# A change to a kernel

A Trainium2 kernel in raw Bass. Each change is traced through the code before it is run; then its result is given, and at the end why.

## The inputs

From the reference program:

~~~python
D_MODEL = 1024
BATCH = 1
SEQ = 512
DEPTH = 1
GRID_W = 64
CTX_LEN = 256
D_MIX = D_MODEL
SSD_WIDTH = D_MIX // 2
SSD_HEADDIM = 64
SSD_HEADS = SSD_WIDTH // SSD_HEADDIM
SSD_GROUPS = 2
HEADS_PER_GROUP = SSD_HEADS // SSD_GROUPS
SSD_STATE = 128
SSD_CONV = 3
SSD_CHUNK = 128
XBC_WIDTH = SSD_WIDTH + 2 * SSD_GROUPS * SSD_STATE
FNET_WIDTH = D_MIX // 4
FNET_GROUPS = 4
FNET_GDIM = FNET_WIDTH // FNET_GROUPS
POOL_WINDOWS = (2, 4, 8, 16)
POOL_WIDTH = D_MIX // 4
POOL_GDIM = POOL_WIDTH // len(POOL_WINDOWS)
D_FF = 256 * ((8 * D_MODEL // 3 + 255) // 256)
FFN_CONV = 3
OFF_Z = 0
OFF_XBC = OFF_Z + SSD_WIDTH
OFF_DT = OFF_XBC + XBC_WIDTH
OFF_FNET = OFF_DT + 2 * SSD_HEADS
OFF_POOL = OFF_FNET + FNET_WIDTH
N_IN = OFF_POOL + POOL_WIDTH
ALPHA = (2.0 * DEPTH) ** 0.25
BETA = (8.0 * DEPTH) ** -0.25
EPS = 1e-6
DEPTH_2 = 2
BLOCK = 128
WINDOW = 128
ROPE_BASE = 10000.0
N_MOD = 6
D_FF_2 = 4 * D_MODEL
A_HEADS = 4
A_HEAD_DIM = D_MODEL // 8
A_GATES = 4 * A_HEADS
def setup_inputs(seed=0):
    out = dict(first_inputs(seed))
    for name, value in second_inputs(seed + 1).items():
        if name != "x":
            out[name + "_2"] = value
    return out
def setup_inputs(seed=0):
    import zlib
    import numpy as np
    out = dict(_drawn_inputs(seed))
    spreads = {}
    factors = {'ctx': 8.0,
     'c_ctx': 8.0,
     'b_ada': 3.841,
     'ssd_conv_b': 8.0,
     'ssd_d': 8.0,
     'ssd_norm_w': 4.563,
     'pool_scale': 7.954,
     'ffn_conv_b': 8.0,
     'norm1_g_2': 3.568,
     'mlstm_norm_g_2': 8.0,
     'swa_q_norm_g_2': 8.0,
     'swa_k_norm_g_2': 8.0,
     'swa_sink_2': 8.0,
     'c_q_norm_g_2': 8.0,
     'c_k_norm_g_2': 8.0}
    for name, (base, spread) in spreads.items():
        noise = np.random.default_rng([zlib.crc32(name.encode()), seed]).standard_normal(out[name].shape)
        drawn = base * np.exp(spread * noise) if base else spread * noise
        out[name] = __import__('jax').numpy.asarray(drawn.astype(out[name].dtype))
    for name, factor in factors.items():
        out[name] = (out[name] * factor).astype(out[name].dtype)
    return out
~~~

## The kernel

This version passes the check below. Parts that the changes do not touch are left out, as marked.

~~~python
from contextlib import ExitStack
from itertools import zip_longest
import numpy as np
import concourse.bass as bass
from concourse import mybir
F32 = mybir.dt.float32
F32R = mybir.dt.float32r
ALU = mybir.AluOpType
ACT = mybir.ActivationFunctionType
AX_X = mybir.AxisListType.X
P = 128
D = 1024
KT = D // P
LAT, CTX = 512, 256
TOK = LAT + CTX
CH = 128
NLAT, NCTX = LAT // CH, CTX // CH
NCH = NLAT + NCTX
BOTH = [(0, LAT), (LAT, CTX)]
ONLY_LAT = [(0, LAT)]
# ... lines 21 to 49 left out
    for n, half in ((ROT32, 32), (ROT64, 64)):
# ... lines 51 to 66 left out
    pos = np.arange(LAT)
# ... lines 68 to 83 left out
        self.sem, self.base = sem, 0
    def at(self, n):
        return self.base + n
    def close(self, n):
        self.base += n
class Order:
    def __init__(self, sem):
        self.sem, self.n = sem, 0
# ... lines 92 to 97 left out
def program(nc, w, out):
    ctx = ExitStack()
    with ctx:
        def sb(name, shape, scope=None, dtype=F32):
            return (scope or ctx).enter_context(nc.sbuf_tensor(name, shape, dtype))
# ... lines 103 to 106 left out
        xT = sb("xT", [P, KT, TOK])
# ... lines 108 to 121 left out
        ps = ctx.enter_context(nc.psum_tensor("ps", [P, 8, 512], F32))
        mixer, stage = ctx.enter_context(ExitStack()), ctx.enter_context(ExitStack())
        def own_memory(name):
            return sb("big" + name, [P, 24576], stage)
        hT, big = sb("hT0", [P, KT, TOK], mixer), own_memory("0")
        ident, ones, blk64 = mats[:, IDENT, :], mats[:, ONES, :], mats[:, BLK64, :]
# ... lines 128 to 131 left out
        mm_done = ctx.enter_context(nc.semaphore("mm_done"))
        loaded = tally("loaded")
        stored = tally("stored")
        mm_free = tally("mm_free")
        mm_free_v = tally("mm_free_v")
# ... lines 137 to 140 left out
        S = {}
        def named(*names):
            for n in names:
                if n not in S:
                    S[n] = tally(n)
            return {n: S[n] for n in names}
        stream = []
        signals = [0]
# ... lines 149 to 157 left out
        W = {}
# ... lines 159 to 166 left out
        DOWN_GROUPS = [(6 * g, min(6, FT - 6 * g)) for g in range(4)]
# ... lines 168 to 262 left out
        def turns(eng, count, period, body, peel=0):
# ... lines 264 to 275 left out
        def at(i, period, j):
            return j if i is None else i * period + j
# ... lines 278 to 298 left out
        def transpose_close(groups):
            tr_ready.close(len(groups))
            tr_free_v.close((len(groups) + 1) // 2)
            tr_free_a.close(len(groups) // 2)
# ... lines 303 to 421 left out
            def close(self):
                for names, n in ((("sum", "mean", "spread_m"), len(self.ranges) * self.centre),
                                 (("centered",), len(self.tiles) * self.centre),
                                 (("sq", "sq_used", "scaled", "out"), len(self.tiles)),
                                 (("std", "recip", "spread"), len(self.ranges)),
                                 (("hi", "lo"), len(self.tiles) * (self.split is not None))):
                    for name in names:
                        self.N[name].close(n)
# ... lines 430 to 457 left out
            def close(self):
                N["hi"].close(len(self.tiles))
                for name in ("lo", "lo_v"):
                    N[name].close(len(self.tiles) // 2)
# ... lines 462 to 467 left out
        def turn_wait(eng, t, v, i, per_turn):
            eng.wait_ge(t.sem, t.at(v) if i is None else i * per_turn + t.at(v))
        def ada_slab(pe, which, n, a, i=None, slabs=0, per_turn=0):
# ... lines 471 to 516 left out
                def _(sp):
                    load_slabs(sp, done[0] + NS)
                @block.tensor
                def _(pe):
                    def slab(i, j):
                        ada_slab(pe, which, slab0 + j, j, i, NS, NS)
                        if j or i is not None:
                            ada_tiles(pe, j - 1, i, NS)
                    turns(pe, count, NS, slab, 1)
                    ada_tiles(pe, count - 1)
                @block.scalar
                def _(act):
                    turns(act, count, NS, lambda i, j: ada_take(act, slab0 + j, j, i, NS, NS), 1)
                @block.vector
                def _(dve):
                    ada_finish(dve, lay, 0, count, bias_col, gain_cols)
            ada_close(count)
        def tile_of(buf, t, n, t0=0, width=None):
# ... lines 535 to 540 left out
        def units_stage(slab0, units, norm, narrow, bias_rows, cleared=(), ada=None,
# ... lines 542 to 589 left out
            with nc.Block() as block:
                @block.sync
                def _(sp):
                    if narrow is not None:
                        sp.dma_start(wnarrow[:, :, :], narrow.rearrange("(k p) n -> p k n", p=P))\
                          .then_inc(loaded.sem, 16)
                    load_slabs(sp, done[0] + NS)
                @block.tensor
                def _(pe):
# ... lines 599 to 609 left out
                    for r in range(2):
# ... lines 611 to 613 left out
                        for k in range(KT):
                            for u in mine:
# ... lines 616 to 620 left out
                                if k == KT - 1:
                                    ins.then_inc(mm_done, 1)
# ... lines 623 to 625 left out
                    for u, (n, x) in enumerate(flat):
# ... lines 627 to 639 left out
                        for k in range(KT):
                            if x[0] == "tile":
                                _, m, t0, nt, _, _ = x
                                ins = pe.matmul(ps[:, u % 4, 0:nt], slab[:, k, m * P:(m + 1) * P],
                                                hT[:, k, t0:t0 + nt], start=(k == 0), stop=(k == KT - 1))
                            else:
                                _, c, c0, nt, _, _ = x
                                ins = pe.matmul(ps[:, u % 4, 0:nt], hT[:, k, c * CH:(c + 1) * CH],
                                                slab[:, k, c0:c0 + nt], start=(k == 0), stop=(k == KT - 1))
                        ins.then_inc(mm_done, 1)
# ... lines 650 to 676 left out
                def _(pool):
                    for view, value in cleared:
                        pool.memset(view, value).then_inc(S["cleared"].sem, 1)
                @block.scalar
                def _(act):
# ... lines 682 to 686 left out
                    for u, (n, x) in enumerate(flat):
# ... lines 688 to 690 left out
                        act.wait_ge(mm_done, signals[slab_of(n)] + m + 1)
                        act.activation(x[4], ps[:, u % 4, 0:x[3]] if len(x[4].shape) == 2 else
                                       ps[:, u % 4, 0:x[3]].rearrange("p (h d) -> p h d", d=x[4].shape[2]),
                                       ACT.Copy, scale=x[5] or 1.0).then_inc(mm_free.sem, 1)
# ... lines 695 to 709 left out
            S["cleared"].close(len(cleared))
            if narrow is not None:
                loaded.close(16)
                S["narrow"].close(1)
# ... lines 714 to 720 stand in the diff
            history = []
            prev_w = None
            for items, reps in segments:
                seg = {"items": [], "reps": reps, "half0": half, "ns": len(items),
                       "sig": signals[items[0][1] + len(items)] - signals[items[0][1]]}
                kinds0 = dict(kinds)
                for it in items:
                    if it[0] == "ada":
                        seg["items"].append({"ada": it[1:]})
                        continue
# ... lines 731 to 740 stand in the diff
                    prev_w = x
                    seg["items"].append(x)
                seg["halves"] = half - seg["half0"]
                seg["kinds"] = {k: kinds[k] - kinds0[k] for k in kinds}
# ... lines 745 to 750 left out
                if reps > 1:
                    n_u = sum(len(x["units"]) for x in seg["items"] if "n" in x)
                    assert n_u % w_units == 0
                    history = history + [(k, v + seg["kinds"][k] * (reps - 1)) for k, v in history[-n_u:]]
                    prev_w = dict(prev_w, n=prev_w["n"] + seg["ns"] * (reps - 1))
# ... lines 756 to 764 left out
            def next_w(s, seg, pos, i):
# ... lines 766 to 768 left out
                first = next(x for x in seg["items"] if "n" in x)
                if i is not None:
                    return first, i + 1, seg
                if s + 1 < len(segs):
                    nxt = segs[s + 1]
                    return next(x for x in nxt["items"] if "n" in x), (None if nxt["reps"] == 1 else 0), nxt
                return None
# ... lines 776 to 787 stand in the diff
                def low(pool, x, i, seg, m):
                    turn_wait(pool, SW["w_hi"], x["half"] + m + 1, i, seg["halves"])
                    pool.tensor_tensor(w_lo[m][:, 0:x["kt"], :],
                                       ring[:, x["n"] % NS, 0:x["kt"], m * P:(m + 1) * P],
# ... lines 792 to 803 stand in the diff
                    def body(s, seg, i):
                        late = []
                        for x in seg["items"]:
                            if "ada" in x:
                                n, which, a = x["ada"]
                                ada_slab(pe, which, n, a, i, seg["ns"], seg["adas"])
                                late.append(a)
                                if len(late) > 2:
# ... lines 812 to 817 stand in the diff
                                if r == 0:
                                    turn_wait(pe, SW["w_lo"], x["half"] + m + 1, i, seg["halves"])
                                if un["reuses"] is not None:
                                    k_, v = un["reuses"]
                                    turn_wait(pe, F[k_], v + 1, i, seg["kinds"][k_])
                                for k in range(x["kt"]):
# ... lines 824 to 826 left out
                                    o = ps[:, un["bank"], 0:nt]
                                    pe.matmul(o, w_hi[m][:, k, :], h, start=(k == 0), stop=False)
                                    pe.matmul(o, w_hi[m][:, k, :], l, start=False, stop=False)
                                    ins = pe.matmul(o, w_lo[m][:, k, :], h, start=False, stop=(k == x["kt"] - 1))
# ... lines 831 to 836 stand in the diff
                        after_of["pe"](pe)
                @block.scalar
                def _(act):
                    x = next(x for x in segs[0]["items"] if "n" in x)
# ... lines 841 to 843 left out
                    def body(s, seg, i):
                        for pos, x in enumerate(seg["items"]):
# ... lines 846 to 848 left out
                            nxt = next_w(s, seg, pos, i)
                            for m in range(2):
                                if nxt is not None:
                                    high(act, *nxt, m)
# ... lines 853 to 858 stand in the diff
                @block.gpsimd
                def _(pool):
                    x = next(x for x in segs[0]["items"] if "n" in x)
                    for m in range(2):
# ... lines 863 to 899 left out
        COL = {}
# ... lines 901 to 926 left out
        COL["swa_q"] = sum(x.shape[0] for x in col_rows)
        COL["swa_k"] = COL["swa_q"] + 1
        n_rows = COL["swa_k"] + 1
        assert n_rows <= 768
# ... lines 931 to 937 stand in the diff
        for g in range(n_lots):
            n = min(P, n_rows - g * P)
            groups.append(([row_in[0:n, g, :]], cols[:, g * P:g * P + n]))
        for k in range(KT):
# ... lines 942 to 944 left out
        with nc.Block() as block:
            @block.sync
            def _(sp):
                n_loads = 0
                def load(dst, src):
                    nonlocal n_loads
                    sp.dma_start(dst, src).then_inc(loaded.sem, 16)
# ... lines 952 to 974 left out
            def _(dve):
                dve.wait_ge(loaded.sem, loaded.at(16 * n_small[0]))
                v_order.step(dve, dve.tensor_copy(d_in.rearrange("p (h q) -> p h q", h=2),
                                                  small[0:4, 0:2].unsqueeze(2).to_broadcast([4, 2, 64])))
                transpose_out(dve, groups, 0)
            @block.tensor
            def _(pe):
                pe.wait_ge(loaded.sem, loaded.at(16 * n_small[0]))
                pe.wait_ge(v_order.sem, 1)
                transpose_pe(pe, groups)
            @block.scalar
            def _(act):
                act.wait_ge(loaded.sem, loaded.at(16 * n_small[0]))
                a = rows[:, A_ROW:A_ROW + 16]
                a_order.step(act, act.activation(a, a, ACT.Exp))
                act.activation(a, a, ACT.Copy, scale=-1.0)
                transpose_out(act, groups, 1)
# ... lines 992 to 996 left out
            def _(dve):
                dve.memset(sil[:, :, :, :], 0.0).then_inc(S["cleared"].sem, 1)
            @block.scalar
            def _(act):
                act.wait_ge(S["cleared"].sem, S["cleared"].at(1))
                for n, (a, b) in enumerate((("c", "c_ctx"), ("c2", "c_ctx2"))):
                    act.activation(sil[:, n, :, 0], cols[:, COL[a]:COL[a] + 8], ACT.Silu)
                    act.activation(sil[:, n, :, 1], cols[:, COL[b]:COL[b] + 8], ACT.Silu)
# ... lines 1005 to 1025 left out
        units = []
# ... lines 1027 to 1094 left out
            def _(act):
                act.wait_ge(v_order.sem, dve_abs[0])
                act.activation(t_a, t_a, ACT.Exp, scale=-1.0).then_inc(S["exp_ln"].sem, 1)
                act.wait_ge(v_order.sem, dve_abs[1])
                act.activation(t_c, t_b, ACT.Ln).then_inc(S["exp_ln"].sem, 1)
# ... lines 1100 to 1104 left out
        seg = tmp[:, 3072:4096].rearrange("p (b h n) -> p b h n", b=2, h=4)
# ... lines 1106 to 1111 left out
        groups = []
# ... lines 1113 to 1118 left out
            def _(pe):
                transpose_pe(pe, groups)
            @block.vector
            def _(dve):
                transpose_out(dve, groups, 0)
            @block.scalar
            def _(act):
                transpose_out(act, groups, 1)
# ... lines 1127 to 1143 left out
            def _(dve):
                dve.wait_ge(S["cs"].sem, S["cs"].at(1))
                v_order.step(dve, dve.tensor_scalar(neg_cs, ps[:, 0, 0:n16], -1.0, None, ALU.mult))
                dve.tensor_tensor(decay, ps[:, 1, 0:n16], neg_cs, ALU.add).then_inc(S["log_decay"].sem, 1)
                dve.memset(tmp[:, 1024:2048], 0.0)
            @block.scalar
            def _(act):
                act.wait_ge(S["log_decay"].sem, S["log_decay"].at(1))
                act.activation(e_tot, ps[:, 1, 0:n16], ACT.Exp)
                act.activation(decay, decay, ACT.Exp)
                for q in range(2):
                    act.wait_ge(S["cb"].sem, S["cb"].at(4 * (q + 1)))
                    act.activation(tmp[:, q * 512:(q + 1) * 512], ps[:, 2 + q, :], ACT.Copy)
# ... lines 1157 to 1165 left out
        R = named("xdt", "bc", "seg", "lmat", "erow", "m", "cdec", "y", "y_out", "ds", "state")
        sig = lambda ins, n: ins.then_inc(R[n].sem, 1)
        wait = lambda eng, n, v: eng.wait_ge(R[n].sem, R[n].at(v))
# ... lines 1169 to 1299 left out
        R = named("zero", "silu", "y", "sq", "var", "std", "w12", "w12_out", "ftok", "ftok_out", "dft", "pooled", "pool")
        with nc.Block() as block:
            @block.gpsimd
            def _(pool):
                sig(pool.memset(small[:, :], 0.0), "zero")
                sig(pool.memset(sums, 0.0), "zero")
# ... lines 1306 to 1318 left out
            def _(act):
# ... lines 1320 to 1329 left out
                for t in range(2):
# ... lines 1331 to 1338 left out
                    act.activation(hT[:, 4 + t, 0:LAT], ps[:, 5, :], ACT.Copy).then_inc(mm_free.sem, 1)
# ... lines 1340 to 1348 left out
            def _(pe):
                for t in range(4):
                    wait(pe, "sq", t + 1)
                    sig(pe.matmul(ps[:, t // 2, :], ones, squares[:, t % 3, :], start=(t % 2 == 0),
                                  stop=(t % 2 == 1)), "var")
                pe.wait_ge(loaded.sem, loaded.at(16 * 11))
# ... lines 1355 to 1378 left out
            def _(dve):
# ... lines 1380 to 1385 left out
                dve.wait_ge(loaded.sem, loaded.at(16 * 11))
# ... lines 1387 to 1417 left out
        def add_gated(gate):
            lay = cur[0]
            def take(t, r, bank):
# ... lines 1421 to 1424 left out
            return take
        def alpha_x(dve):
            for k in range(KT):
                v_order.step(dve, dve.tensor_scalar(xT[:, k, 0:LAT], xT[:, k, 0:LAT], ALPHA, None, ALU.mult))
# ... lines 1429 to 1435 stand in the diff
                    return [sb(f"{name}_{what}_{p}", [P, tiles, n], scope, F32R) for p in ("hi", "lo")]
# ... lines 1437 to 1449 stand in the diff
        def ffn_parts(what, tiles, n):
            return [sb(f"ffn_{what}_{p}", [P, tiles, n], ffn, F32R) for p in ("hi", "lo")]
        h_parts = ffn_parts("h", KT, LAT)
        NW, SLOTS = 3, 12
        w_hi, w_lo = zip(*(ffn_parts(f"w{b}", KT, P) for b in range(NW)))
# ... lines 1455 to 1457 left out
        norm = modulated(1, True, xT, None, ONLY_LAT, (*h_parts, sums), post)
        R = named("alpha", "centre", "conv", "gelu", "prod", "a_hi", "a_lo", "drained")
# ... lines 1460 to 1464 left out
        w_units = [u for u in ffn_units if u[0] != "ada"]
# ... lines 1466 to 1483 left out
        wait = lambda eng, n, v: eng.wait_ge(R[n].sem, R[n].at(v))
        with nc.Block() as block:
            @block.sync
            def _(sp):
                load_slabs(sp, done[0] + NS)
            @block.tensor
            def _(pe):
# ... lines 1491 to 1493 left out
                first = ups[0:2]
                for k in range(KT):
                    norm.ready(pe, 0, k)
                    for v, (_, n, m, kt, _, _) in enumerate(first):
                        if k == 0:
                            pe.wait_ge(SW["w_lo"].sem, SW["w_lo"].at(v + 1))
# ... lines 1500 to 1503 left out
                        if k == KT - 1:
                            ins.then_inc(mm_done, 1)
                for u in ffn_units:
# ... lines 1507 to 1512 left out
                    kind, n, m, kt = u[0:4]
                    i = index_of[u]
                    pe.wait_ge(SW["w_lo"].sem, SW["w_lo"].at(i + 1))
                    if kind == "up":
                        v = up_no[u]
                        bank, hi, lo, k0 = v % 4, h_parts[0], h_parts[1], 0
                        if v >= 4:
                            wait(pe, "conv", v - 3)
                    else:
                        d, g = down_no[u], u[4]
                        bank, hi, lo, k0 = down_bank(d), a_hi, a_lo, DOWN_GROUPS[g][0] % SLOTS
# ... lines 1524 to 1536 left out
                    ins.then_inc(mm_done, 1)
# ... lines 1538 to 1540 left out
            def _(act):
# ... lines 1542 to 1546 left out
                                   ACT.Copy).then_inc(SW["w_hi"].sem, 1)
# ... lines 1548 to 1551 left out
                for u in ffn_units:
# ... lines 1553 to 1574 left out
                    if j is not None:
                        for m in range(2):
                            t = 2 * j + m
                            wait(act, "prod", t + 1)
                            if t >= SLOTS:
                                act.wait_ge(mm_done, group_end[t // 6 - 2])
                            sig(act.activation(a_hi[:, t % SLOTS, :], sum_tile(j, 0, m), ACT.Copy), "a_hi")
            @block.gpsimd
            def _(pool):
                def low(i):
                    _, n, m, kt = w_units[i][0:4]
                    pool.wait_ge(SW["w_hi"].sem, SW["w_hi"].at(i + 1))
                    pool.tensor_tensor(w_lo[i % NW][:, 0:kt, :], ring[:, n % NS, 0:kt, m * P:(m + 1) * P],
                                       w_hi[i % NW][:, 0:kt, :].bitcast(F32), ALU.subtract)\
                        .then_inc(SW["w_lo"].sem, 1)
# ... lines 1590 to 1609 left out
            def _(dve):
# ... lines 1611 to 1616 left out
                for u in w_units:
                    if u[0] == "down":
                        dve.wait_ge(mm_done, end_of(u))
# ... lines 1620 to 1626 left out
                    j, half = u[4], u[5]
                    v_at, first = v_order.n, up_no[u] - 1
                    for tap_no, tap in enumerate(TAPS):
                        dy, dx = tap // 3 - 1, tap % 3 - 1
                        y0, y1, x0, x1 = max(0, -dy), GRID_H - max(0, dy), max(0, -dx), GRID_W - max(0, dx)
                        for m in range(2):
                            tile = FT * half + 2 * j + m
                            o = on_grid(sum_tile(j, half, m))[:, y0:y1, x0:x1]
                            if tap_no == 0:
                                wait(dve, "centre", first + m + 1)
# ... lines 1637 to 1656 left out
        hT, big = sb("hT1", [P, KT, TOK], mixer), own_memory("1")
        post = post_norm("ln2_g", "ln2_b")
        def mlp_stage(layer, ranges):
            with ExitStack() as scope:
# ... lines 1661 to 1664 left out
                w_parts = list(zip(parts("w0", KT, P), parts("w1", KT, P)))
                norm = modulated(1, False, xT, None, ranges, (*h_parts, sb(f"h{layer}", [P, 4, LAT], scope)))
                mlp(layer, ranges, norm, h_parts, m_parts, w_parts)
        def mlp(layer, ranges, norm, h_parts, m_parts, w_parts):
            (h_hi, h_lo), (m_hi, m_lo) = h_parts, m_parts
            n_r = len(ranges)
            R = named("m_hi", "m_lo")
            gated = add_gated(40)
            first = W[f"mlp_{layer}"]
            n_u, per_q = 2 * n_r, 8 * n_r
            relus = [squares[:, b, :] for b in range(3)] + [rstd[:, 0:LAT]]
# ... lines 1676 to 1683 stand in the diff
                def high(dve, i, m):
# ... lines 1685 to 1703 stand in the diff
                    hooks["k"] = lambda pe, i, k, r: norm.ready(pe, r, k)
                return relu, hooks
            def back(q, j):
                def take(i, m, r, bank, un):
                    if q:
# ... lines 1709 to 1715 stand in the diff
                items, last_w2 = [], n
                for j in range(4):
                    take, hooks = hidden(q, j, last_w2)
                    items.append(("w", n, KT, (h_hi, h_lo, 0), ranges, "act", take, hooks))
# ... lines 1720 to 1724 left out
                for j in range(4):
                    take, hooks = back(q, j)
# ... lines 1727 to 1732 left out
            segments = [segments[0], (segments[1][0], 2), segments[3]]
            after = None
            if layer == 0:
                after = lambda dve: ada_finish(dve, 2, 0, 24, COL["b_ada2_1"], (COL["norm1_1"], COL["norm2_1"]))
# ... lines 1737 to 1742 left out
        def head_norms(jobs, load=None):
# ... lines 1744 to 1746 left out
            with nc.Block() as block:
                @block.sync
                def _(sp):
                    if load is not None:
                        load(sp)
                @block.tensor
                def _(pe):
                    for u, (src, n, _, hd_mat, hd) in enumerate(jobs):
                        pe.wait_ge(R["sq"].sem, R["sq"].at(u + 1))
                        if u >= 4:
                            pe.wait_ge(R["std"].sem, R["std"].at(u - 3))
                        pe.matmul(ps[:, u % 4, 0:n], hd_mat, squares[:, u % 3, 0:n], start=True, stop=True)\
                          .then_inc(R["var"].sem, 1)
                @block.scalar
                def _(act):
# ... lines 1762 to 1768 left out
                    for u, (src, n, _, _, _) in enumerate(jobs):
                        if u >= 3:
                            act.wait_ge(R["var"].sem, R["var"].at(u - 2))
                        act.activation(squares[:, u % 3, 0:n], src, ACT.Square).then_inc(R["sq"].sem, 1)
# ... lines 1773 to 1776 left out
                def _(dve):
                    for u, (src, n, gain, _, _) in enumerate(jobs):
                        t = temps[u % 2][:, 0:n]
                        dve.wait_ge(R["std"].sem, R["std"].at(u + 1))
                        v_order.step(dve, dve.reciprocal(t, t))
                        v_order.mark(dve.scalar_tensor_tensor(src, src, gain, t, ALU.mult, ALU.mult))
# ... lines 1783 to 1788 left out
                def _(pe):
                    for u, t in enumerate(tiles):
                        if u >= 4:
                            pe.wait_ge(R["sin"].sem, R["sin"].at(u - 3))
                        pe.matmul(ps[:, u % 4, :], mats[:, rot, :], t, start=True, stop=True)\
                          .then_inc(R["rot"].sem, 1)
                @block.vector
                def _(dve):
                    for u, t in enumerate(tiles):
                        dve.wait_ge(R["rot"].sem, R["rot"].at(u + 1))
                        v_order.step(dve, dve.tensor_tensor(t, t, cos, ALU.mult))
                        ins = dve.tensor_tensor(squares[:, u % 3, :], ps[:, u % 4, :], sin, ALU.mult)
                        ins.then_inc(R["sin"].sem, 1)
                        dve.wait_ge(R["sin"].sem, R["sin"].at(u + 1))
                        v_order.step(dve, dve.tensor_tensor(t, t, squares[:, u % 3, :], ALU.add))
            for n in R:
                R[n].close(len(tiles))
        def attention(jobs, scale, bufs, side=()):
# ... lines 1807 to 1809 left out
            wait = lambda eng, n, v: eng.wait_ge(R[n].sem, R[n].at(v))
# ... lines 1811 to 1814 left out
                def _(pool):
                    for dst, factor in side:
                        pool.tensor_tensor(dst, dst, factor, ALU.mult)
# ... lines 1818 to 1881 left out
                        sig(dve.tensor_scalar(sc[:, b, 0:width], sc[:, b, 0:width], den, None, ALU.mult), "norm")
# ... lines 1883 to 1921 left out
        def band_attention(qb, kb, vb, out_t, sc, pt, bands, tops, nsink, dens, side):
# ... lines 1923 to 1952 left out
            with nc.Block() as block:
                @block.gpsimd
                def _(pool):
                    g_order.step(pool, pool.memset(bands, 0.0))
                    pool.tensor_copy(bands[:, PREV * CH:(PREV + 1) * CH], mats[:, M_PREV, :])
                    sig(pool.tensor_copy(bands[:, NEXT * CH:(NEXT + 1) * CH], mats[:, M_NEXT, :]), "bands")
                    for dst, factor in side:
                        pool.tensor_tensor(dst, dst, factor, ALU.mult)
# ... lines 1961 to 2015 left out
                def _(dve):
# ... lines 2017 to 2034 left out
                    def norm(p):
# ... lines 2036 to 2043 left out
                    def take(p):
# ... lines 2045 to 2058 left out
                def _(act):
# ... lines 2060 to 2066 left out
                    def take(p):
# ... lines 2068 to 2082 left out
                        take(p)
                        if p >= 1:
                            give(p - 1)
                    give(n_p - 1)
            for n, v in (("bands", 1), ("nsink", 1), ("edge", len(edges)), ("qk", n_p), ("top", 2 * n_p), ("exp", 2 * n_p), ("den", 2 * n_p),
# ... lines 2088 to 2110 stand in the diff
            assert used[0] <= 24576
            return big[:, used[0] - n:used[0]].rearrange(pattern, **kw)
        used = [0]
        qa = part(4 * TOK, "p (t n) -> p t n", t=4)
        ka = part(4 * TOK, "p (t n) -> p t n", t=4)
# ... lines 2116 to 2122 left out
        units = []
# ... lines 2124 to 2165 left out
            def _(act):
                act.wait_ge(v_order.sem, dve_abs[0])
                act.activation(t_a, t_a, ACT.Exp, scale=-1.0).then_inc(S["exp_ln"].sem, 1)
                act.wait_ge(v_order.sem, dve_abs[1])
                act.activation(t_c, t_b, ACT.Ln).then_inc(S["exp_ln"].sem, 1)
        S["exp_ln"].close(2)
        groups = []
# ... lines 2173 to 2180 left out
            def _(pe):
                transpose_pe(pe, groups)
            @block.vector
            def _(dve):
                transpose_out(dve, groups, 0)
            @block.scalar
            def _(act):
                transpose_out(act, groups, 1)
# ... lines 2189 to 2193 left out
        kinds = raw.rearrange("p (d k) n -> p d k n", k=2)
# ... lines 2195 to 2214 left out
        R = named("plain", "b_rows", "rows", "turned", "rp", "w_sum", "w_all")
        sig = lambda ins, n: ins.then_inc(R[n].sem, 1)
        wait = lambda eng, n, v: eng.wait_ge(R[n].sem, R[n].at(v))
        with nc.Block() as block:
            @block.gpsimd
            def _(pool):
                g_order.step(pool, pool.memset(keep, 1.0))
                pool.memset(by_c(keep)[:, 0, :, 0:1], 0.0)
                pool.memset(by_c(keep)[:, 1, :, CH - 1:CH], 0.0)
                pool.memset(m_in, 0.0)
                sig(pool.memset(shift, 0.0), "plain")
                for st in c_state:
                    pool.memset(st, 0.0)
# ... lines 2228 to 2276 left out
            def _(act):
                wait(act, "w_sum", 1)
                act.activation(em, ps[:, 0, N4:2 * N4], ACT.Exp, scale=-1.0)
                act.activation(carry, ps[:, 0, 2 * N4:3 * N4], ACT.Exp)
                act.activation(w_all, w_all, ACT.Exp)
        for n in R:
            R[n].close(1)
        R = named("bc", "cols", "seg", "p_exp", "p", "m", "qs", "kw", "mem", "h", "iw", "rd", "masked")
# ... lines 2285 to 2415 left out
        R = named("sq", "ssq", "std", "scaled", "turned", "out_a", "out_v")
# ... lines 2417 to 2453 left out
            def _(pe):
                for c in range(NCH):
                    wait(pe, "scaled", c + 1)
                    for h in range(4):
                        b, o = bank_of(2 * h + int(c >= NLAT))
                        o += (c - (NLAT if c >= NLAT else 0)) * CH
                        ins = pe.transpose(ps[:, b, o:o + CH], h_tok[:, c, h, :], ident)
                sig(ins, "turned")
# ... lines 2462 to 2476 left out
            def _(pe):
                for r, (t0, n) in enumerate(BOTH):
                    ins = pe.matmul(ps[:, r, 0:n], mats[:, SWAP, :], kb[:, 0, t0:t0 + n], start=True, stop=True)
                ins.then_inc(S["swapped"].sem, 1)
            @block.vector
            def _(dve):
                dve.wait_ge(S["swapped"].sem, S["swapped"].at(1))
                for r, (t0, n) in enumerate(BOTH):
                    dve.tensor_copy(kb[:, 1, t0:t0 + n], ps[:, r, 0:n])
# ... lines 2486 to 2496 left out
        hT, big = sb("hT2", [P, KT, TOK], mixer), own_memory("2")
# ... lines 2498 to 2505 left out
        units = [[("tile", m, 0, LAT, qc[:, 2 * s + m, :], None) for m in range(2)] for s in range(4)]
# ... lines 2507 to 2510 left out
            def _(sp):
                sp.dma_start(tabs, w["const_tables"][T_CC:T_CC + 2].rearrange("t p n -> p t n"))\
                  .then_inc(loaded.sem, 16)
                sp.wait_ge(loaded.sem, loaded.at(16))
# ... lines 2515 to 2535 left out
        groups = [([xT[:, k, c * CH:(c + 1) * CH] for k in range(4 * q, 4 * q + 4)],
                   y_out[:, c, q * 512:(q + 1) * 512]) for c in range(NLAT) for q in range(2)]
        with nc.Block() as block:
            @block.tensor
            def _(pe):
                transpose_pe(pe, groups)
            @block.vector
            def _(dve):
                transpose_out(dve, groups, 0)
            @block.scalar
            def _(act):
                transpose_out(act, groups, 1)
            @block.sync
            def _(sp):
                for c in range(NLAT):
                    sp.wait_ge(tr_free_v.sem, tr_free_v.at(c + 1))
                    sp.wait_ge(tr_free_a.sem, tr_free_a.at(c + 1))
                    sp.dma_start(out[0, c * CH:(c + 1) * CH, :], y_out[:, c, :]).then_inc(stored.sem, 16)
                sp.wait_ge(stored.sem, stored.at(16 * NLAT))
# ... lines 2555 to 2575 left out
~~~

## The check

Each version is built for the chip and then run in the instruction-level simulator with its race detector on. The run must end, and the outputs must be finite and agree with the reference within bounds. A version can fail by a data race, a semaphore race, a deadlock, NaN or inf, wrong values, a read of memory that it has not written, or a refusal by the build. The simulator fills memory that was never written with NaN and refuses most reads of bytes that still belong to an earlier tile.

## Change 1, to the kernel above

~~~diff
--- before.py
+++ after.py
@@ -714,7 +714,9 @@
         SW = named("w_hi", "w_lo")
         def val(x, i, per):
             return x if i is None else i * per + x
-        def split_stage(w_parts, segments, norm, after=None, w_units=4, after_of={}, until=0):
+        def unit_order(n_r, first):
+            return [(m, r) for r in range(n_r) for m in range(2)] if first else [(m, r) for m in range(2) for r in range(n_r)]
+        def split_stage(w_parts, segments, norm, after=None, w_units=4, after_of={}, until=0, on_sync=None):
             w_hi, w_lo = w_parts
             F = {"act": mm_free, "dve": mm_free_v}
             segs, half, unit, kinds = [], 0, 0, {"act": 0, "dve": 0}
@@ -731,10 +733,10 @@
                     x = dict(zip(("n", "kt", "rhs", "ranges", "eng", "take", "hooks"), it[1:]))
                     x["half"], x["prev"], x["units"] = half, prev_w, []
                     half += 2
-                    for m in range(2):
-                        for r in range(len(x["ranges"])):
+                    x["first"] = prev_w is None
+                    for pos, (m, r) in enumerate(unit_order(len(x["ranges"]), x["first"])):
                             u = len(history)
-                            x["units"].append({"m": m, "r": r, "bank": u % w_units, "idx": kinds[x["eng"]],
+                            x["units"].append({"m": m, "r": r, "pos": pos, "bank": u % w_units, "idx": kinds[x["eng"]],
                                                "reuses": history[u - w_units] if u >= w_units else None})
                             history.append((x["eng"], kinds[x["eng"]]))
                             kinds[x["eng"]] += 1
@@ -776,12 +778,14 @@
             with nc.Block() as block:
                 @block.sync
                 def _(sp):
+                    if on_sync is not None:
+                        on_sync(sp)
                     load_slabs(sp, done[0] + NS)
                 def high(act, x, i, seg, m):
                     if m == 0:
                         wait_slab(act, x["n"], i, seg["ns"])
                     if x["prev"] is not None:
-                        v = signals[x["prev"]["n"]] + (m + 1) * len(x["prev"]["ranges"])
+                        v = signals[x["prev"]["n"]] + 1 + max(un["pos"] for un in x["prev"]["units"] if un["m"] == m)
                         act.wait_ge(mm_done, val(v, i, seg["sig"]))
                     act.activation(w_hi[m][:, 0:x["kt"], :], ring[:, x["n"] % NS, 0:x["kt"], m * P:(m + 1) * P],
                                    ACT.Copy).then_inc(SW["w_hi"].sem, 1)
@@ -792,12 +796,13 @@
                                        w_hi[m][:, 0:x["kt"], :].bitcast(F32), ALU.subtract)\
                         .then_inc(SW["w_lo"].sem, 1)
                 def takes(eng, name, x, i, seg, m):
-                    for un in x["units"]:
-                        if un["m"] == m and x["eng"] == name:
-                            v = signals[x["n"]] + m * len(x["ranges"]) + un["r"] + 1
+                    n_r = len(x["ranges"])
+                    for un in x["units"][m * n_r:(m + 1) * n_r]:
+                        if x["eng"] == name:
+                            v = signals[x["n"]] + un["pos"] + 1
                             eng.wait_ge(mm_done, val(v, i, seg["sig"]))
                             bank = ps[:, un["bank"], 0:x["ranges"][un["r"]][1]]
-                            x["take"](i, m, un["r"], bank, un).then_inc(F[name].sem, 1)
+                            x["take"](i, un["m"], un["r"], bank, un).then_inc(F[name].sem, 1)
                 @block.tensor
                 def _(pe):
                     norm.pe(pe)
@@ -812,6 +817,21 @@
                                     ada_tiles(pe, late.pop(0), i, seg["adas"])
                                 continue
                             H, L, k0 = x["rhs"]
+                            if x["first"]:
+                                for m in range(2):
+                                    turn_wait(pe, SW["w_lo"], x["half"] + m + 1, i, seg["halves"])
+                                for r, (t0, nt) in enumerate(x["ranges"]):
+                                    for k in range(x["kt"]):
+                                        x["hooks"]["k"](pe, i, k, r)
+                                        h, l = H[:, k0 + k, t0:t0 + nt], L[:, k0 + k, t0:t0 + nt]
+                                        for un in x["units"][2 * r:2 * r + 2]:
+                                            o, m = ps[:, un["bank"], 0:nt], un["m"]
+                                            pe.matmul(o, w_hi[m][:, k, :], h, start=(k == 0), stop=False)
+                                            pe.matmul(o, w_hi[m][:, k, :], l, start=False, stop=False)
+                                            ins = pe.matmul(o, w_lo[m][:, k, :], h, start=False, stop=(k == x["kt"] - 1))
+                                            if k == x["kt"] - 1:
+                                                ins.then_inc(mm_done, 1)
+                                continue
                             for un in x["units"]:
                                 m, r = un["m"], un["r"]
                                 t0, nt = x["ranges"][r]
@@ -831,6 +851,8 @@
                                 ins.then_inc(mm_done, 1)
                                 while late:
                                     ada_tiles(pe, late.pop(0), i, seg["adas"])
+                            if "pe_after" in x["hooks"]:
+                                x["hooks"]["pe_after"](pe)
                         assert not late
                     run(pe, body)
                     if "pe" in after_of:
@@ -853,6 +875,8 @@
                                 if "act_half" in x["hooks"]:
                                     x["hooks"]["act_half"](act, i, m)
                                 takes(act, "act", x, i, seg, m)
+                            if "act_after" in x["hooks"]:
+                                x["hooks"]["act_after"](act)
                     run(act, body)
                     if "act" in after_of:
                         after_of["act"](act)
@@ -931,7 +955,6 @@
         n_lots = (n_rows + P - 1) // P
         tok_in = big[:, 0:NCH * D].rearrange("p (c d) -> p c d", c=NCH)
         row_in = big[:, NCH * D:NCH * D + 768].rearrange("p (g f) -> p g f", f=P)
-        ctx2_in = big[:, 8192:8192 + NCTX * D].rearrange("p (c d) -> p c d", c=NCTX)
         d_in = big[0:4, 12288:12288 + P]
         DT_B, A_ROW, GATE_B, SINK = 0, 16, 32, 48
         groups = []
@@ -1429,7 +1452,7 @@
         def post_norm(g, b):
             return Norm(True, ONLY_LAT, xT, xT, lambda k, r: cols[:, COL[g] + k:COL[g] + k + 1],
                         lambda k, r: cols[:, COL[b] + k:COL[b] + k + 1], sems=FIRST_NORM)
-        def output_projection(name, ranges, more=None):
+        def output_projection(name, ranges, more=None, second_ctx=False):
             stage.close()
             with ExitStack() as scope:
                 def parts(what, tiles, n):
@@ -1437,13 +1460,37 @@
                 h_parts = parts("h", KT, sum(r[1] for r in ranges))
                 w_parts = list(zip(parts("w0", KT, P), parts("w1", KT, P)))
                 halves, gated = Halves(ranges, *h_parts, more), add_gated(16)
+                R = named("ctx_turned", "ctx_out")
+                ctx_in = sb("second_ctx", [P, NCTX, D], scope) if second_ctx else None
+                ctx_tiles = [range(0, 3), range(3, 6), range(6, KT)]
+                def load_ctx(sp):
+                    sp.dma_start(ctx_in[:, :, :], w["ctx_2"][0].rearrange("(c p) d -> p c d", p=P)).then_inc(loaded.sem, 16)
+                def turn_ctx(pe, lot):
+                    pe.wait_ge(loaded.sem, loaded.at(16))
+                    for k in ctx_tiles[lot]:
+                        if k >= 4:
+                            pe.wait_ge(R["ctx_out"].sem, R["ctx_out"].at(k - 3))
+                        for c in range(NCTX):
+                            ins = pe.transpose(ps[:, 4 + k % 4, c * P:(c + 1) * P], ctx_in[:, c, k * P:(k + 1) * P], ident)
+                        ins.then_inc(R["ctx_turned"].sem, 1)
+                def take_ctx(act, lot):
+                    for k in ctx_tiles[lot]:
+                        act.wait_ge(R["ctx_turned"].sem, R["ctx_turned"].at(k + 1))
+                        act.activation(xT[:, k, LAT:TOK], ps[:, 4 + k % 4, 0:CTX], ACT.Copy).then_inc(R["ctx_out"].sem, 1)
                 items = []
                 for j in range(4):
                     hooks = {"k": lambda pe, i, k, r: halves.ready(pe, r, k)} if j == 0 else {}
+                    if second_ctx and j:
+                        hooks["pe_after"] = lambda pe, j=j: turn_ctx(pe, j - 1)
+                        hooks["act_after"] = lambda act, j=j: take_ctx(act, j - 1)
                     items.append(("w", W[name] + j, KT, (*h_parts, 0), ranges, "dve",
                                   lambda i, m, r, bank, un, j=j: gated(2 * j + m, r, bank), hooks))
-                split_stage(w_parts, [(items, 1)], halves)
-        output_projection("out", ONLY_LAT, alpha_x)
+                split_stage(w_parts, [(items, 1)], halves, on_sync=load_ctx if second_ctx else None)
+                if second_ctx:
+                    loaded.close(16)
+                    for t in R.values():
+                        t.close(KT)
+        output_projection("out", ONLY_LAT, alpha_x, True)
         post = post_norm("ln1_g", "ln1_b")
         mixer.close()
         ffn = ExitStack()
@@ -1676,8 +1723,9 @@
             v_at = v_order.n
             ada_first[0] = 0
             def hidden(q, j, last_w2):
+                order_ = unit_order(n_r, q == 0 and j == 0)
                 def relu(i, m, r, bank, un):
-                    u = q * per_q + j * n_u + m * n_r + r
+                    u = q * per_q + j * n_u + un["pos"]
                     if u >= 4:
                         turn_wait(nc.scalar, R["m_lo"], u - 3, i, per_q)
                     return nc.scalar.activation(relus[u % 4][:, 0:ranges[r][1]], bank, ACT.Relu)
@@ -1685,19 +1733,23 @@
                     if q and j == 0 and m == 0:
                         v = signals[last_w2]
                         dve.wait_ge(mm_done, val(v, i, signals[last_w2] - signals[last_w2 - (8 if layer else 12)]))
-                    for r, (t0, nt) in enumerate(ranges):
-                        u = q * per_q + j * n_u + m * n_r + r
+                    for pos in range(m * n_r, (m + 1) * n_r):
+                        tile, r = order_[pos]
+                        t0, nt = ranges[r]
+                        u = q * per_q + j * n_u + pos
                         sq = relus[u % 4][:, 0:nt]
                         turn_wait(dve, mm_free, u + 1, i, per_q)
                         dve.tensor_tensor(sq, sq, sq, ALU.mult).then_inc(v_order.sem, 1)
                         dve.wait_ge(v_order.sem, val(v_at + u + 1, i, per_q))
-                        dve.tensor_copy(m_hi[:, 2 * j + m, t0:t0 + nt], sq).then_inc(R["m_hi"].sem, 1)
+                        dve.tensor_copy(m_hi[:, 2 * j + tile, t0:t0 + nt], sq).then_inc(R["m_hi"].sem, 1)
                 def low(pool, i, m):
-                    for r, (t0, nt) in enumerate(ranges):
-                        u = q * per_q + j * n_u + m * n_r + r
+                    for pos in range(m * n_r, (m + 1) * n_r):
+                        tile, r = order_[pos]
+                        t0, nt = ranges[r]
+                        u = q * per_q + j * n_u + pos
                         turn_wait(pool, R["m_hi"], u + 1, i, per_q)
-                        pool.tensor_tensor(m_lo[:, 2 * j + m, t0:t0 + nt], relus[u % 4][:, 0:nt],
-                                           m_hi[:, 2 * j + m, t0:t0 + nt].bitcast(F32), ALU.subtract)\
+                        pool.tensor_tensor(m_lo[:, 2 * j + tile, t0:t0 + nt], relus[u % 4][:, 0:nt],
+                                           m_hi[:, 2 * j + tile, t0:t0 + nt].bitcast(F32), ALU.subtract)\
                             .then_inc(R["m_lo"].sem, 1)
                 hooks = {"dve_half": high, "pool_half": low}
                 if q == 0 and j == 0:
@@ -1709,7 +1761,7 @@
                         turn_wait(nc.vector, mm_free_v, un["idx"] - per_q + 1, i, per_q)
                     return gated(2 * j + m, r, bank)
                 def operand(pe, i, k, r):
-                    turn_wait(pe, R["m_lo"], q * per_q + k * n_r + r + 1, i, per_q)
+                    turn_wait(pe, R["m_lo"], q * per_q + (r * 2 + k if q == 0 and k < 2 else k * n_r + r) + 1, i, per_q)
                 return take, ({"k": operand} if j == 0 else {})
             segments, n, ada_no = [], first, 0
             for q in range(4):
@@ -2088,23 +2140,6 @@
                          ("norm", 2 * n_p), ("turned", 2 * n_p), ("turned_a", n_p), ("turned_v", n_p), ("pv", n_p),
                          ("pv_out", n_p)):
                 R[n].close(v)
-        groups = [([ctx2_in[:, c, k * P:(k + 1) * P] for c in range(NCTX)], xT[:, k, LAT:TOK]) for k in range(KT)]
-        with nc.Block() as block:
-            @block.sync
-            def _(sp):
-                sp.dma_start(ctx2_in, w["ctx_2"][0].rearrange("(c p) d -> p c d", p=P)).then_inc(loaded.sem, 16)
-            @block.tensor
-            def _(pe):
-                pe.wait_ge(loaded.sem, loaded.at(16))
-                transpose_pe(pe, groups)
-            @block.vector
-            def _(dve):
-                transpose_out(dve, groups, 0)
-            @block.scalar
-            def _(act):
-                transpose_out(act, groups, 1)
-        loaded.close(16)
-        transpose_close(groups)
         cur[0] = 1
         def part(n, pattern, **kw):
             used[0] += n
~~~

### Trace

**Step 1, the hunks.**
- `unit_order` is new, and `split_stage` gains `on_sync`.
- Item set-up adds `x["first"]` and `pos`, and the first item is numbered range-major.
- `on_sync(sp)` runs before `load_slabs`. `high` takes its `mm_done` value from the largest `pos`.
- `takes` slices units by position.
- PE gets a first-item path with k outside a pair of units, plus `pe_after`. ACT gets `act_after`.
- `ctx2_in` is deleted.
- `output_projection` gains `second_ctx`: a [128, 2, 1024] F32 buffer, semaphores `ctx_turned` and `ctx_out`, banks 4 to 7, and writes to `xT[:, k, LAT:TOK]`.
- `hidden`, `high`, `low` and `operand` in the mlp are re-indexed.
- The old ctx_2 block and its closes are removed.

**Step 2, numbering.** With two ranges, the first item's order is (0,0), (1,0), (0,1), (1,1) as (m,r), positions 0 to 3, banks 0 to 3. With one range it is (0,0), (1,0), as before. The index `kinds` and `history` follow position. Item 1 begins at u=4 and reuses `history[0]`, bank 0. `takes` releases in position order: m=0 slices 0:2, m=1 slices 2:4. Release number and bank therefore agree.

**Step 3, does the new PE path skip a bank wait?** It has no `reuses` wait. The first item has at most 4 units and `w_units=4` by default, so `u >= w_units` is never true and `reuses` is None. The mlp's own call to `split_stage` is not printed. Its `relus[u % 4]` fits four units.

**Step 4, weight overwrites.** ACT's `high(item 1, m=0)` waits for `signals + 1 + max pos`. For m=0 that is pos 2, value 3. At the last k of r=1, pos 2's last matmul is issued before pos 3's. The Trainium skill's TensorE page says matmuls complete in program order. At value 3 every read of `w_hi[0]` and `w_lo[0]` is therefore over. For m=1 the value is 4. For an ordinary item the formula gives `(m+1)*n_r`, the old number. `dict(prev_w, n=...)` keeps `units`, so the lookup works across repeated segments.

**Step 5, can ACT and PE block each other on the first item?** PE waits for both `w_lo` halves. The first item has no `prev`, so neither `high` waits for `mm_done`. PE has already issued `norm.pe`. ACT then waits for value 3 before any take. PE reaches pos 3 without a release, since four banks are fresh. Item 1's m=0 needs that `high` and Pool's `low` after it, then the releases of banks 0 and 1, which ACT's m=0 takes give. There is no cycle in the printed lines.

**Step 6, scratch shared with the norm.** `relus` aliases `squares` and `rstd`. Unit u=1 is now (1,0), finished when only range 0 is ready. Could the relu overwrite `squares[:, 1]` while range 1's norm runs? ACT's m=0 turn first executes `high(act, *nxt, m)`, waiting for value 3, and pos 2 needs every `norm.ready(pe, 1, k)`. Takes 0 and 1 come after it; takes 2 and 3 follow value 4. The hazard is closed by that wait.

**Step 7, PSUM during the norm.** Bank 1 is now written after range 0 is ready, where formerly it waited for range 1. If range 1's statistics sat in bank 1, an engine could still be reading it. The `Norm` bank lines are left out. The FFN's first pair uses banks 0 and 1 after range 0 only, but over one range. This stays a residual risk, not a finding.

**Step 8, mlp indices.** In `hidden` q=0, j=0, u=0..3 map through `order_` to tiles 0,1,0,1 and ranges 0,0,1,1. The relu uses `un["pos"]`; `high` and `low` use the same u. `m_hi` tile is `2*j + tile`. At u=2: tile 0, `t0=512`, and `relus[2]` was written from (0,1). These agree. `operand` for q=0, k<2 waits for `r*2+k+1`: k=1, r=0 gives 2 (pos 1), and k=0, r=1 gives 3 (pos 2). k=2, r=0 gives 5, the first unit of j=1. With one range `r*2+k` is k. The repeated segment is q=1, so the special case does not enter it. Reuse of `relus` waits `m_lo` at u-3, in unchanged order.

**Step 9, ada items.** The first path's `continue` bypasses the `late` loop. Entries are lost only if no later unit pops them. Items are printed as a "w" append first, with the ada lines left out; any held tile is popped by the next item's unit, before `assert not late`.

**Step 10, second ctx load.** The buffer is 8192 bytes per partition. In that scope h parts take 32768 and w parts 16384, 57344 in all, while `stage.close()` frees 98304. The DMA adds 16 to `loaded`. Each `turn_ctx` waits `loaded.at(16)`, and `loaded.close(16)` comes after the stage. No other printed increment of `loaded` falls in it. Source and destination both run p, c, d, with no partition step in a later dimension.

**Step 11, turning by hand.** Item 1: after its units PE transposes k=0,1,2 into banks 4,5,6, with no release wait. ACT has by then issued both highs for item 2, then takes 1 to 3. Item 2: k=3 in bank 7; k=4 waits `ctx_out` 1, k=5 waits 2, both given in ACT's previous turn. Item 3: k=6 waits 3, k=7 waits 4; the fourth came from k=3 in lot 1. ACT has no next weights there and goes to lot 2. No circular wait arises. Totals are 8 and 8, matching `t.close(KT)`.

**Step 12, banks and operands.** Each k uses columns 0:256 of its bank, and its increment is on the second transpose. Completion in order covers the first. DVE takes banks 0 to 3 and ACT reads 4 to 7, so no same-bank collision follows. The transposes are F32 into F32 PSUM, and ACT reads PSUM and writes SBUF, which the skill's PSUM page allows. No accumulation group lives in 4 to 7: this stage has no ada item, and `Halves` is printed only with hi/lo counts.

**Step 13, who touches `xT[:, k, LAT:TOK]` meanwhile?** `alpha_x` writes `0:LAT`. The gated adds, post norms and FFN norm take `ONLY_LAT`. The old block filled these columns only after the FFN. An FFN scratch use of them would now corrupt ctx_2; the unseen `sum_tile` lines could hold one, but none is printed.

**Step 14, the removed block.** `transpose_close(groups)` goes with the transposes, `loaded.close(16)` with the DMA, so later `tr_free_v.at(c + 1)` bases stay consistent. `groups` is reassigned before its next use. The deletion of `ctx2_in` leaves no printed reader. The next stage reads ctx columns written in an earlier `Block`.

**Step 15, weighing.** The riskiest new access is the relu into norm scratch for unit (1,0); `high`'s wait for `max pos` plus one closes it. Remaining doubt lies in the statistics banks and in hidden uses of the ctx columns. The forecast is a pass.

Verdict before the run: it passes the check (chance of passing: 84 in 100).

### Result

The version passed the check. It also gave the right result on a Trainium2 chip.

## Why change 1 passed

A near version failed with a data race:

~~~text
RaceCondition: Single-core race (core 0)
READ(xT) without proper synchronization with prior op WRITE(xT) which is DVE instruction #1327, but this READ is only synchronized with DVE instructions through #1325.
Prior Instruction I-11407 : DVE TensorScalarPtr wait:S[mm_done]>=207 out=[dt.float32@xT_set:[[6144, 128], [1, 512]]] in=[dt.float32@ps_set:[[4096, 128], [1, 512]], dt.float32@mods_set+128:[[288, 128], [1, 1]], dt.float32@xT_set:[[6144, 128], [1, 512]]] op0=AluOpType.mult reverse0=False op1=AluOpType.add reverse1=False apply_transpose=False is_tensor_scalar_addr=False is_scalar_tensor_tensor=True is_tensor_tensor_scan=False negate_second_output=False  update:S[mm_free_v]++1
[cut]
~~~

From that version to this one:

~~~diff
--- before.py
+++ after.py
@@ -803,5 +803,5 @@
                             eng.wait_ge(mm_done, val(v, i, seg["sig"]))
                             bank = ps[:, un["bank"], 0:x["ranges"][un["r"]][1]]
-                            x["take"](i, m, un["r"], bank, un).then_inc(F[name].sem, 1)
+                            x["take"](i, un["m"], un["r"], bank, un).then_inc(F[name].sem, 1)
                 @block.tensor
                 def _(pe):
~~~

The easiest place to break is `takes`. With two ranges the first item runs (m, r) as (0,0), (1,0), (0,1), (1,1), so `x["units"][m * n_r:(m + 1) * n_r]` for loop value 0 holds tiles 0 and 1 of range 0. The loop variable is no longer the tile. `x["take"](i, un["m"], un["r"], bank, un)` restores it. The projection's take calls `gated(2 * j + m, r, bank)`, so position 1 updates tile 1 of `xT`. The one printed call of `output_projection` passes `ONLY_LAT`, where `m` and `un["m"]` agree; the call with two ranges, where they differ, must stand in the left-out lines.

The near version passed `m`. Position 1 (bank 1) then updated tile 0, range 0, which position 0 had just written. The message's prior write fits position 0: a DVE op on `ps_set` at offset 0, input and output `xT_set` at offset 0 with 512 columns. The reader is cut; likely it is the next DVE take, synchronised only through #1325 while the write is #1327.

The message reports a read of `xT` with no wait on a DVE write; if the reader is that DVE take, the VectorE page gives the rule: a same-engine read after write needs more than queue order, such as a semaphore. With distinct tiles there is no such pair. Before the change each half held units of one m, so `m` and `un["m"]` were equal. The near version would also have added one tile's product into the other; that outcome was not run. The mlp's first take, `relu`, does not use its `m`.

The trace in hindsight. The forecast was right. Step 2 came closest: it recounted order, slices, banks and releases, but never asked which tile number reaches the take, the point the near version broke. The closing choice of the relu scratch as riskiest missed it too.

The values in steps 4, 8, 10 and 11 recount correctly. Steps 3, 7, 9 and 13 leaned on left-out lines: the mlp's `w_units`, the `Norm` banks, the placing of ada items, and FFN use of the context columns. The pass settles steps 7 and 13 for the simulator, and the correct chip run reported no trouble there.

To carry over. When a change reorders units so that a loop's slice no longer holds a single tile, check that every callback that uses its argument as the tile index receives the unit's own tile index and not the loop variable. Otherwise two in-place updates can fall on one tile with no wait between them.
